# Clean-up of module constants, an unused prefetch helper, the shared output-projection helpers and the pooling mixer's semaphore list

A Trainium2 kernel in raw Bass, reviewed for correctness before it was run.

## The reference

~~~python
import math
import jax, jax.numpy as jnp
from jax import lax
import numpy as np
D_MODEL = 1024
BATCH = 1
SEQ = 256
DEPTH = 4
N_MIXERS = 3
N_LAYERS_A = (DEPTH + 2) // 3
N_LAYERS_B = (DEPTH + 1) // 3
N_LAYERS_C = DEPTH // 3
DEEPNORM_ALPHA = (2.0 * DEPTH) ** 0.25
DEEPNORM_BETA = (8.0 * DEPTH) ** -0.25
LN_EPS = 1e-5
F32 = jnp.float32
GDN_HEADS = 8
GDN_HEAD_DIM = 128
GDN_WIDTH = GDN_HEADS * GDN_HEAD_DIM
GDN_CONV = 5
GDN_CHUNK = 64
GDN_IN = 4 * GDN_WIDTH + 4 * GDN_HEADS
ATT_HEADS = 16
ATT_KV_HEADS = 4
ATT_HEAD_DIM = 64
ATT_GROUP = ATT_HEADS // ATT_KV_HEADS
ATT_WINDOW = 128
ATT_QBLOCK = 128
ATT_KSPAN = ATT_QBLOCK + 2 * ATT_WINDOW
ATT_IN = (ATT_HEADS + 2 * ATT_KV_HEADS) * ATT_HEAD_DIM
REL_BUCKETS = 32
REL_MAX_DIST = 128
POOL_WINDOWS = (2, 4, 8, 16)
POOL_GROUPS = len(POOL_WINDOWS)
POOL_GROUP_DIM = D_MODEL // POOL_GROUPS
N_EXPERTS = 16
N_EXPERT_GROUPS = 4
EXPERTS_PER_GROUP = N_EXPERTS // N_EXPERT_GROUPS
TOP_K = 2
EXPERT_DIM = 512
MOE_BLOCK = 256
kernel_name = "hybrid_gdn_swa_pool_moe_encoder"
def _layer_norm(x, g, b):
    xf = x.astype(F32)
    mu = jnp.mean(xf, -1, keepdims=True)
    xc = xf - mu
    var = jnp.mean(xc * xc, -1, keepdims=True)
    return (xc * lax.rsqrt(var + LN_EPS) * g.astype(F32) + b.astype(F32)).astype(x.dtype)
def _l2norm(t):
    tf = t.astype(F32)
    return tf * lax.rsqrt(jnp.sum(tf * tf, -1, keepdims=True) + 1e-6)
def _depthwise_conv_centred(u, w):
    k = w.shape[0]
    return lax.conv_general_dilated(
        u, w[:, None, :], window_strides=(1,), padding=[(k // 2, k // 2)],
        dimension_numbers=("NWC", "WIO", "NWC"), feature_group_count=u.shape[-1])
def _chunk_gated_delta(q, k, v, g, beta):
    b, s, h, dk = q.shape
    dv = v.shape[-1]
    c = GDN_CHUNK
    n = s // c
    def to_chunks(t):
        t = t.astype(F32).reshape((b, n, c, h) + t.shape[3:])
        return jnp.moveaxis(t, 3, 1)
    q, k, v, g, beta = (to_chunks(t) for t in (q, k, v, g, beta))
    G = jnp.cumsum(g, axis=-1)
    idx = jnp.arange(c)
    incl = idx[:, None] >= idx[None, :]
    strict = idx[:, None] > idx[None, :]
    gamma = jnp.exp(jnp.where(incl, G[..., :, None] - G[..., None, :], -jnp.inf))
    kk = jnp.einsum("bhntd,bhnsd->bhnts", k, k)
    m = jnp.where(strict, kk * gamma, 0.0) * beta[..., :, None]
    tri = m + jnp.eye(c, dtype=F32)
    rhs = jnp.concatenate([v * beta[..., None], k * (beta * jnp.exp(G))[..., None]], axis=-1)
    sol = lax.linalg.triangular_solve(tri, rhs, left_side=True, lower=True, unit_diagonal=True)
    u, w = sol[..., :dv], sol[..., dv:]
    aqk = jnp.einsum("bhntd,bhnsd->bhnts", q, k) * gamma
    qd = q * jnp.exp(G)[..., None]
    kd = k * jnp.exp(G[..., -1:] - G)[..., None]
    dend = jnp.exp(G[..., -1])
    def step(state, inp):
        u_c, w_c, aqk_c, qd_c, kd_c, d_c = inp
        v_new = u_c - jnp.einsum("bhck,bhkv->bhcv", w_c, state)
        o_c = jnp.einsum("bhck,bhkv->bhcv", qd_c, state) + jnp.einsum("bhts,bhsv->bhtv", aqk_c, v_new)
        state = state * d_c[..., None, None] + jnp.einsum("bhck,bhcv->bhkv", kd_c, v_new)
        return state, o_c
    xs = tuple(jnp.moveaxis(t, 2, 0) for t in (u, w, aqk, qd, kd, dend))
    _, o = lax.scan(step, jnp.zeros((b, h, dk, dv), F32), xs)
    return jnp.transpose(o, (1, 0, 3, 2, 4)).reshape(b, s, h, dv)
def gated_deltanet_mixer(x, w_in, conv_w, a_log, dt_bias, norm_w, w_out):
    b, s, _ = x.shape
    proj = x @ w_in
    qkv = jax.nn.silu(_depthwise_conv_centred(proj[..., :3 * GDN_WIDTH], conv_w))
    z = proj[..., 3 * GDN_WIDTH:4 * GDN_WIDTH].reshape(b, s, GDN_HEADS, GDN_HEAD_DIM)
    gates = proj[..., 4 * GDN_WIDTH:].reshape(b, s, 4, GDN_HEADS).astype(F32)
    q, k, v = (t.reshape(b, s, GDN_HEADS, GDN_HEAD_DIM) for t in jnp.split(qkv, 3, axis=-1))
    q = _l2norm(q) * GDN_HEAD_DIM ** -0.5
    k = _l2norm(k)
    decay = -jnp.exp(a_log.astype(F32)) * jax.nn.softplus(gates[:, :, 0:2] + dt_bias.astype(F32))
    beta = jax.nn.sigmoid(gates[:, :, 2:4])
    o_fwd = _chunk_gated_delta(q, k, v, decay[:, :, 0], beta[:, :, 0])
    flip = lambda t: jnp.flip(t, axis=1)
    o_bwd = flip(_chunk_gated_delta(flip(q), flip(k), flip(v), flip(decay[:, :, 1]), flip(beta[:, :, 1])))
    o = o_fwd + o_bwd
    o = o * lax.rsqrt(jnp.mean(o * o, -1, keepdims=True) + 1e-6) * norm_w.astype(F32) * jax.nn.silu(z.astype(F32))
    return o.reshape(b, s, GDN_WIDTH).astype(x.dtype) @ w_out
def _t5_bucket(rel):
    half = REL_BUCKETS // 2
    max_exact = half // 2
    n = jnp.abs(rel)
    large = max_exact + (jnp.log(jnp.maximum(n, 1).astype(F32) / max_exact)
                         / math.log(REL_MAX_DIST / max_exact) * (half - max_exact)).astype(jnp.int32)
    large = jnp.minimum(large, half - 1)
    return (rel > 0).astype(jnp.int32) * half + jnp.where(n < max_exact, n, large)
def windowed_gqa_mixer(x, w_in, sink, rel_bias, w_out):
    b, s, _ = x.shape
    qw = ATT_HEADS * ATT_HEAD_DIM
    kw = ATT_KV_HEADS * ATT_HEAD_DIM
    proj = x @ w_in
    q = (proj[..., :qw] * ATT_HEAD_DIM ** -0.5).reshape(b, s, ATT_KV_HEADS, ATT_GROUP, ATT_HEAD_DIM)
    k = proj[..., qw:qw + kw].reshape(b, s, ATT_KV_HEADS, ATT_HEAD_DIM)
    v = proj[..., qw + kw:].reshape(b, s, ATT_KV_HEADS, ATT_HEAD_DIM)
    pad = ((0, 0), (ATT_WINDOW, ATT_WINDOW), (0, 0), (0, 0))
    kp = jnp.pad(k, pad)
    vp = jnp.pad(v, pad)
    rel = jnp.arange(ATT_KSPAN)[None, :] - ATT_WINDOW - jnp.arange(ATT_QBLOCK)[:, None]
    in_window = jnp.abs(rel) <= ATT_WINDOW
    bias = jnp.transpose(rel_bias[_t5_bucket(rel)], (2, 0, 1)).astype(F32)
    bias = bias.reshape(ATT_KV_HEADS, ATT_GROUP, ATT_QBLOCK, ATT_KSPAN)
    sink_l = sink.astype(F32).reshape(ATT_KV_HEADS, ATT_GROUP)[None, :, :, None]
    def block(j):
        start = j * ATT_QBLOCK
        qj = lax.dynamic_slice_in_dim(q, start, ATT_QBLOCK, axis=1)
        kj = lax.dynamic_slice_in_dim(kp, start, ATT_KSPAN, axis=1)
        vj = lax.dynamic_slice_in_dim(vp, start, ATT_KSPAN, axis=1)
        logits = jnp.einsum("bqgrd,bkgd->bgrqk", qj, kj, preferred_element_type=F32) + bias
        kpos = start - ATT_WINDOW + jnp.arange(ATT_KSPAN)
        valid = in_window & ((kpos >= 0) & (kpos < s))[None, :]
        logits = jnp.where(valid, logits, -jnp.inf)
        mx = jnp.maximum(jnp.max(logits, -1), sink_l)
        p = jnp.exp(logits - mx[..., None])
        den = jnp.sum(p, -1) + jnp.exp(sink_l - mx)
        o = jnp.einsum("bgrqk,bkgd->bqgrd", p / den[..., None], vj.astype(F32))
        return o.reshape(b, ATT_QBLOCK, qw).astype(x.dtype)
    o = lax.map(block, jnp.arange(s // ATT_QBLOCK))
    o = jnp.moveaxis(o, 0, 1).reshape(b, s, qw)
    return o @ w_out
def multiscale_pool_mixer(x, w_in, w_group, scale, w_out):
    b, s, _ = x.shape
    u = (x @ w_in).astype(F32).reshape(b, s, POOL_GROUPS, POOL_GROUP_DIM)
    csum = jnp.pad(jnp.cumsum(u, axis=1), ((0, 0), (1, 0), (0, 0), (0, 0)))
    pos = jnp.arange(s)
    mixed = []
    for gi, win in enumerate(POOL_WINDOWS):
        lo = jnp.clip(pos - win // 2, 0, s)
        hi = jnp.clip(pos + win - win // 2, 0, s)
        cs = csum[:, :, gi]
        mean = (jnp.take(cs, hi, axis=1) - jnp.take(cs, lo, axis=1)) / (hi - lo).astype(F32)[None, :, None]
        mixed.append(mean - u[:, :, gi])
    m = jnp.stack(mixed, axis=2)
    y = jnp.einsum("bsgc,gcd->bsgd", m, w_group.astype(F32)).reshape(b, s, D_MODEL) * scale.astype(F32)
    return y.astype(x.dtype) @ w_out
def grouped_moe(x, router_w, router_b, w_gate, w_up, w_down):
    b, s, d = x.shape
    t = b * s
    xf = x.reshape(t, d)
    scores = jax.nn.sigmoid(jnp.dot(xf, router_w, preferred_element_type=F32))
    biased = (scores + router_b.astype(F32)).reshape(t, N_EXPERT_GROUPS, EXPERTS_PER_GROUP)
    group_score = jnp.sum(lax.top_k(biased, TOP_K)[0], axis=-1)
    group = jnp.argmax(group_score, axis=-1)
    in_group = biased[jnp.arange(t), group]
    _, local = lax.top_k(in_group, TOP_K)
    expert = group[:, None] * EXPERTS_PER_GROUP + local
    gate = jnp.take_along_axis(scores, expert, axis=1)
    gate = gate / jnp.sum(gate, -1, keepdims=True)
    n_assign = t * TOP_K
    e_flat = expert.reshape(n_assign)
    order = jnp.argsort(e_flat)
    e_sorted = e_flat[order]
    tok_sorted = order // TOP_K
    gate_sorted = gate.reshape(n_assign)[order]
    counts = jnp.zeros((N_EXPERTS,), jnp.int32).at[e_flat].add(1)
    starts = jnp.cumsum(counts) - counts
    padded = (counts + MOE_BLOCK - 1) // MOE_BLOCK * MOE_BLOCK
    pends = jnp.cumsum(padded)
    pstarts = pends - padded
    dest = pstarts[e_sorted] + jnp.arange(n_assign) - starts[e_sorted]
    n_blocks = -(-n_assign // MOE_BLOCK) + N_EXPERTS
    row_tok = jnp.full((n_blocks * MOE_BLOCK,), t, jnp.int32).at[dest].set(tok_sorted)
    block_expert = jnp.minimum(
        jnp.sum((jnp.arange(n_blocks) * MOE_BLOCK)[:, None] >= pends[None, :], -1), N_EXPERTS - 1)
    x_rows = jnp.concatenate([xf, jnp.zeros((1, d), xf.dtype)])[row_tok].reshape(n_blocks, MOE_BLOCK, d)
    def expert_block(args):
        xr, e = args
        hdn = jax.nn.silu(xr @ w_gate[e]) * (xr @ w_up[e])
        return hdn @ w_down[e]
    y_rows = lax.map(expert_block, (x_rows, block_expert)).reshape(n_blocks * MOE_BLOCK, d)
    contrib = y_rows[dest] * gate_sorted[:, None].astype(x.dtype)
    out = jax.ops.segment_sum(contrib, tok_sorted, num_segments=t)
    return out.reshape(b, s, d)
def setup_inputs(seed: int = 0) -> dict:
    key = jax.random.key(seed)
    ks = jax.random.split(key, 24)
    nrm = lambda k, shape, sc: jax.random.normal(k, shape, jnp.float32) * sc
    x = nrm(ks[0], (BATCH, SEQ, D_MODEL), 1.0)
    a_w_in = nrm(ks[1], (N_LAYERS_A, D_MODEL, GDN_IN), D_MODEL ** -0.5)
    a_conv = nrm(ks[2], (N_LAYERS_A, GDN_CONV, 3 * GDN_WIDTH), GDN_CONV ** -0.5)
    a_A_log = jnp.log(jax.random.uniform(ks[3], (N_LAYERS_A, 2, GDN_HEADS), jnp.float32, 1.0, 16.0))
    dt = jnp.exp(jax.random.uniform(ks[4], (N_LAYERS_A, 2, GDN_HEADS), jnp.float32,
                                    math.log(1e-3), math.log(1e-1)))
    a_dt_bias = dt + jnp.log(-jnp.expm1(-dt))
    a_norm_w = 1.0 + nrm(ks[5], (N_LAYERS_A, GDN_HEAD_DIM), 0.02)
    a_w_out = nrm(ks[6], (N_LAYERS_A, GDN_WIDTH, D_MODEL), GDN_WIDTH ** -0.5 * DEEPNORM_BETA)
    b_w_in = nrm(ks[7], (N_LAYERS_B, D_MODEL, ATT_IN), D_MODEL ** -0.5)
    b_sink = nrm(ks[8], (N_LAYERS_B, ATT_HEADS), 1.0)
    b_w_out = nrm(ks[9], (N_LAYERS_B, ATT_HEADS * ATT_HEAD_DIM, D_MODEL),
                  (ATT_HEADS * ATT_HEAD_DIM) ** -0.5 * DEEPNORM_BETA)
    rel_bias = nrm(ks[10], (REL_BUCKETS, ATT_HEADS), 0.5)
    c_w_in = nrm(ks[11], (N_LAYERS_C, D_MODEL, D_MODEL), D_MODEL ** -0.5)
    c_w_group = nrm(ks[12], (N_LAYERS_C, POOL_GROUPS, POOL_GROUP_DIM, POOL_GROUP_DIM), POOL_GROUP_DIM ** -0.5)
    c_scale = 1.0 + nrm(ks[13], (N_LAYERS_C, D_MODEL), 0.1)
    c_w_out = nrm(ks[14], (N_LAYERS_C, D_MODEL, D_MODEL), D_MODEL ** -0.5 * DEEPNORM_BETA)
    router_w = nrm(ks[15], (D_MODEL, N_EXPERTS), D_MODEL ** -0.5)
    router_b = nrm(ks[16], (N_EXPERTS,), 0.01)
    moe_w_gate = nrm(ks[17], (DEPTH, N_EXPERTS, D_MODEL, EXPERT_DIM), D_MODEL ** -0.5)
    moe_w_up = nrm(ks[18], (DEPTH, N_EXPERTS, D_MODEL, EXPERT_DIM), D_MODEL ** -0.5)
    moe_w_down = nrm(ks[19], (DEPTH, N_EXPERTS, EXPERT_DIM, D_MODEL), EXPERT_DIM ** -0.5 * DEEPNORM_BETA)
    ln_g = 1.0 + nrm(ks[20], (DEPTH, 2, D_MODEL), 0.02)
    ln_b = nrm(ks[21], (DEPTH, 2, D_MODEL), 0.02)
    return {"x": x, "a_w_in": a_w_in, "a_conv": a_conv, "a_A_log": a_A_log, "a_dt_bias": a_dt_bias,
            "a_norm_w": a_norm_w, "a_w_out": a_w_out, "b_w_in": b_w_in, "b_sink": b_sink,
            "b_w_out": b_w_out, "rel_bias": rel_bias, "c_w_in": c_w_in, "c_w_group": c_w_group,
            "c_scale": c_scale, "c_w_out": c_w_out, "router_w": router_w, "router_b": router_b,
            "moe_w_gate": moe_w_gate, "moe_w_up": moe_w_up, "moe_w_down": moe_w_down,
            "ln_g": ln_g, "ln_b": ln_b}
def reference(x, a_w_in, a_conv, a_A_log, a_dt_bias, a_norm_w, a_w_out, b_w_in, b_sink, b_w_out,
              rel_bias, c_w_in, c_w_group, c_scale, c_w_out, router_w, router_b,
              moe_w_gate, moe_w_up, moe_w_down, ln_g, ln_b):
    for i in range(DEPTH):
        kind, j = i % N_MIXERS, i // N_MIXERS
        if kind == 0:
            h = gated_deltanet_mixer(x, a_w_in[j], a_conv[j], a_A_log[j], a_dt_bias[j], a_norm_w[j], a_w_out[j])
        elif kind == 1:
            h = windowed_gqa_mixer(x, b_w_in[j], b_sink[j], rel_bias, b_w_out[j])
        else:
            h = multiscale_pool_mixer(x, c_w_in[j], c_w_group[j], c_scale[j], c_w_out[j])
        x = _layer_norm(DEEPNORM_ALPHA * x + h, ln_g[i, 0], ln_b[i, 0])
        f = grouped_moe(x, router_w, router_b, moe_w_gate[i], moe_w_up[i], moe_w_down[i])
        x = _layer_norm(DEEPNORM_ALPHA * x + f, ln_g[i, 1], ln_b[i, 1])
    return x
_drawn_inputs = setup_inputs
def setup_inputs(seed=0):
    import zlib
    import numpy as np
    out = dict(_drawn_inputs(seed))
    spreads = {}
    factors = {'a_norm_w': 3.199, 'b_sink': 8.0}
    for name, (base, spread) in spreads.items():
        noise = np.random.default_rng([zlib.crc32(name.encode()), seed]).standard_normal(out[name].shape)
        drawn = base * np.exp(spread * noise) if base else spread * noise
        out[name] = __import__('jax').numpy.asarray(drawn.astype(out[name].dtype))
    for name, factor in factors.items():
        out[name] = (out[name] * factor).astype(out[name].dtype)
    return out
~~~

## The kernel before

This version passed the check below.

Parts that the change does not touch are left out, as marked.

~~~python
import concourse.bass as bass
from concourse import mybir
from contextlib import ExitStack
F32 = mybir.dt.float32
I32 = mybir.dt.int32
U8 = mybir.dt.uint8
ALU = mybir.AluOpType
ACT = mybir.ActivationFunctionType
AX = mybir.AxisListType
P = 128
D = 1024
SEQ = 256
NT = SEQ // P
NC = D // P
HALF = 512
DEPTH = 4
ALPHA = (2.0 * DEPTH) ** 0.25
LN_EPS = 1e-5
NE = 16
NG = 4
EPG = NE // NG
FF = 512
NF = FF // P
SLOTS = 64
PASSES = -(-SEQ // SLOTS)
EXPERT_PAIRS = NE // 2
GH = 8
NQ = 6
TAPS = 5
LEVELS = 7
BIG = 1e30
AH, KVH, AD = 16, 4, 64
AIN = (AH + 2 * KVH) * AD
WINDOW = 128
SPAN = 3 * P
NBUCKET = 32
TROW = 512
POOL = (2, 4, 8, 16)
class Sem:
    def __init__(self, nc, ctx, name):
        self.h = ctx.enter_context(nc.semaphore(name))
        self.base = 0
    def at(self, n):
        return self.base + n
    def close(self, n):
        self.base += n
def bc(ap, axis, n):
    dims = [list(x) for x in ap.ap]
    dims.insert(axis, [0, n])
    return bass.AP(ap.tensor, ap.offset, dims)
def reversed_blocks(ap, blocks):
    return bass.AP(ap.tensor, ap.offset + P - 1, [list(ap.ap[0]), [P, blocks], [-1, P]])
SHARED = {"att_" + a: "gdn_" + g for a, g in (
    ("head_ready", "own_ready"), ("scores_done", "tr_done"), ("maxed", "rn_ready"), ("probs_raw", "norm_ready"),
    ("probs_ready", "vb_ready"), ("turned", "nt_done"), ("pt_ready", "nt_ready"), ("o_done", "kk_done"),
    ("o_ready", "nm_ready"), ("chain", "gate_chain"), ("ones_row", "gates_done"), ("tabled", "shifted"))}
SHARED.update({"pool_chain": "gdn_gate_chain", "pool_padded": "gdn_nmT_done", "pool_mixed": "gdn_mt_ready",
               "pool_grouped": "gdn_aq_ready", "pool_u_done": "gdn_grow_done"})
class Core:
    def __init__(self, nc, ctx, ins):
        self.nc, self.ctx, self.ins = nc, ctx, ins
        sb = lambda name, shape, dt=F32: ctx.enter_context(nc.sbuf_tensor(name, shape, dt))
        self.X = sb("X", [P, NT, D])
        self.XT = sb("XT", [P, NC, SEQ])
        self.LN = sb("LN", [P, 2 * D])
        self.WGU = [sb(f"WGU{b}", [P, NC, 2, FF]) for b in range(2)]
        self.WD = [sb(f"WD{b}", [P, NF, D]) for b in range(2)]
        self.M = sb("M", [P, 16384])
        self.SC = sb("SC", [P, 2656])
        self.RW = sb("RW", [P, NC, NE])
        self.RB = sb("RB", [P, NE])
        self.LNT = sb("LNT", [P, P])
        self.C = sb("C", [P, CONST_COLS])
        self.MASK = sb("MASK", [P, LEVELS * 6 * P], U8)
        self.small = sb("small", [P, 440])
        self.maxcnt = sb("maxcnt", [P, 1], I32)
        self.bank = [ctx.enter_context(nc.psum_tensor(f"bank{i}", [P, HALF], F32)) for i in range(8)]
        c = self.C
# ... lines 79 to 85 left out
        self.earlier = c[:, 1216:1344]
        self.staged = self.WGU[0].rearrange("p a b c -> p (a b c)")[:, 0:LEVELS * 3 * 64]
        self.norms_raw = self.WGU[0].rearrange("p a b c -> p (a b c)")[:, 2048:2048 + P]
        self.sems = {}
    def sem(self, name):
        name = SHARED.get(name, name)
        if name not in self.sems:
            self.sems[name] = Sem(self.nc, self.ctx, name)
        return self.sems[name]
CONST_COLS = 1344
def load_inputs(k, first_loads):
    nc, ins = k.nc, k.ins
    with nc.Block() as block:
# ... lines 99 to 101 left out
        def _(sp):
# ... lines 103 to 105 left out
            sp.dma_start(k.RW[:], ins["router_w"].rearrange("(k p) e -> p k e", p=P)).then_inc(router.h, 16)
            sp.dma_start(k.RB[:], bass.AP(ins["router_b"].tensor, 0, [[0, P], [1, NE]])).then_inc(router.h, 16)
            for j, name in enumerate(("ln_g", "ln_b")):
                sp.dma_start(k.norms_raw[64 * j:64 * j + 64, :], ins[name].rearrange("l w (c p) -> (l w c) p", p=P)) \
# ... lines 110 to 120 left out
        turned.close(NT)
def transpose_x(k, source, done, ready=None):
    for t in range(NT):
        if ready is not None:
            ready(t)
        for c in range(NC):
            last = k.nc.tensor.transpose(k.bank[4 + c // 2][:, (c % 2) * SEQ + t * P:(c % 2) * SEQ + t * P + P],
                                         source[:, t, c * P:c * P + P], k.ident)
        last.then_inc(done[t].h, 1)
def gate_up_loaded(k, pre, b=""):
    return [k.sem(f"{pre}gu_loaded{b}_{half}") for half in ("lo", "hi")]
def load_gate_up_half(k, eng, layer, e, to, loaded, half):
    rows = slice(half * NC // 2, (half + 1) * NC // 2)
    for j, name in enumerate(("moe_w_gate", "moe_w_up")):
        w = k.ins[name].rearrange("l e a b -> (l e) a b")[bass.ds(layer * NE + e, 1)].rearrange("o (k p) n -> p (o k) n", p=P)
        eng.dma_start(to[:, rows, j, :], w[:, rows, :]).then_inc(loaded[half].h, 16)
def load_gate_up(k, eng, layer, e, to, loaded):
    for half in range(2):
        load_gate_up_half(k, eng, layer, e, to, loaded, half)
def load_down(k, eng, layer, e, to, loaded):
    w = k.ins["moe_w_down"].rearrange("l e a b -> (l e) a b")[bass.ds(layer * NE + e, 1)]
    eng.dma_start(to[:, :, :], w.rearrange("o (k p) n -> p (o k) n", p=P)).then_inc(loaded.h, 16)
def third_buffers(k):
    return (k.M[:, 0:8192].rearrange("p (c j n) -> p c j n", c=NC, j=2),
            [k.M[:, 8192 + 4096 * b:12288 + 4096 * b].rearrange("p (f n) -> p f n", f=NF) for b in range(2)])
def prefetch_first_pair(k, eng, layer):
    for b in range(2):
        load_gate_up(k, eng, layer, b, k.WGU[b], gate_up_loaded(k, "", b))
        load_down(k, eng, layer, b, k.WD[b], k.sem(f"wd_loaded{b}"))
def prefetch_third(k, eng, layer):
    gu, wd = third_buffers(k)
    load_gate_up(k, eng, layer, 2, gu, gate_up_loaded(k, "third_"))
    for b in range(2):
        load_down(k, eng, layer, 2 + b, wd[b], k.sem("third_wd_loaded0" if b == 0 else "third_wd_loaded1"))
def load_norm(k, eng, layer, which):
    for j, name in enumerate(("ln_g", "ln_b")):
        row = k.ins[name][layer, which]
        eng.dma_start(k.LN[:, j * D:(j + 1) * D], bass.AP(row.tensor, row.offset, [[0, P], [1, D]])).then_inc(k.sem("ln_loaded").h, 16)
def keep_clock(k, n, bank=7):
    for _ in range(n):
        k.nc.tensor.matmul(k.bank[bank][:, :], k.ident, k.C[:, 0:HALF], start=True, stop=True)
def warm_table(k, function):
    k.nc.scalar.activation(k.small[:, 31:32], k.ident[:, 0:1], function)
def norm(k, layer, which, last=False, more_loads=None):
    nc = k.nc
    gain, shift = k.LN[:, 0:D], k.LN[:, D:2 * D]
    stats = k.small[:, 0:24]
    mv = k.small[:, 24:28]
    rstd = k.small[:, 28:30]
    shifted = k.small[:, 30:31]
    XN = k.SC[:, 0:2048].rearrange("p (t n) -> p t n", t=NT)
    column = lambda shift, c: k.LNT[:, 64 * shift + (2 * layer + which) * NC + c:64 * shift + (2 * layer + which) * NC + c + 1]
    with nc.Block() as block:
        ln_loaded, var_ready, sqrt_done, scale_ready, xn_ready, x_ready, turned, xt_ready, stored, chain = (
# ... lines 175 to 180 left out
        def _(sp):
            if more_loads is not None:
                more_loads(sp)
            if last:
# ... lines 185 to 233 left out
        def _(pe):
            if not last:
                keep_clock(k, 7)
                transpose_x(k, XN, [turned] * NT, lambda t: pe.wait_ge(xn[t].h, xn[t].at(1)))
            if which == 1 and not last:
                keep_clock(k, 3, 0)
            if which == 0 and not last:
                if layer == 0:
                    pe.wait_ge(k.sem("router_loaded").h, 32)
                for c in range(NC):
                    pe.wait_ge(xt_ready.h, xt_ready.at(c + 1))
                    for t in range(NT):
                        nc.tensor.matmul(k.bank[t][:, 0:NE], k.XT[:, c, t * P:(t + 1) * P], k.RW[:, c, :],
                                         start=(c == 0), stop=(c == NC - 1))
        ln_loaded.close(32)
        var_ready.close(NT)
        sqrt_done.close(NT)
        x_ready.close(NT)
        for s in (scale_ready, *xn):
            s.close(1)
        if last:
            stored.close(32)
        else:
            turned.close(NT)
            xt_ready.close(NC)
def residual(k):
    for t in range(NT):
        for h in range(2):
            last = k.nc.tensor.matmul(k.bank[2 * t + h][:, :], k.alphaI, k.X[:, t, h * HALF:(h + 1) * HALF],
                                      start=True, stop=False, skip_group_check=True)
    return last
def project_out(k, w_loaded, count, WO, ready=None):
    nc = k.nc
    if ready is not None:
        ready()
    residual(k)
    w_loaded()
    for t in range(NT):
        for h in range(2):
            for c in range(NC):
                last = nc.tensor.matmul(k.bank[2 * t + h][:, :], k.XT[:, c, t * P:(t + 1) * P],
                                        WO[:, c, h * HALF:(h + 1) * HALF], start=False, stop=(c == NC - 1),
                                        skip_group_check=True)
    return last
def moe_tables(k):
    sm, sc = k.small, k.SC
    r = {}
    r["pos"] = sm[:, 32:32 + NT * NE].rearrange("p (t e) -> p t e", t=NT)
    r["gate"] = sm[:, 32 + NT * NE:32 + 2 * NT * NE].rearrange("p (t e) -> p t e", t=NT)
    r["both"] = sm[:, 32:32 + 2 * NT * NE].rearrange("p (q e) -> p q e", e=NE)
    r["own"] = sm[:, 320:328].rearrange("p (q o) -> p q o", o=2)
    r["XG"] = sc[:, 0:1024].rearrange("p (c s) -> p c s", c=NC)
    r["sel"] = sc[:, 1024:1280].rearrange("p (t s) -> p t s", t=NT)
    r["gsel"] = sc[:, 1280:1536].rearrange("p (t s) -> p t s", t=NT)
    r["selT"] = sc[:, 1536:1792]
    r["H"] = sc[:, 1792:2048]
    r["HT"] = sc[:, 2048:2304].rearrange("p (j c s) -> p j c s", j=2, c=2)
    r["Y"] = k.XT[:].rearrange("p c t -> p (c t)")[:, 0:1024]
    return r
def route(k, layer):
    nc = k.nc
    T = moe_tables(k)
# ... lines 296 to 301 left out
    with nc.Block() as block:
# ... lines 303 to 305 left out
        def _(pe):
# ... lines 307 to 309 left out
            m = mask.rearrange("p (t e) -> p t e", t=NT)
            nc.tensor.matmul(k.bank[6][:, 0:NE], k.strict, m[:, 0, :], start=True, stop=True)
            nc.tensor.matmul(k.bank[6][:, NE:2 * NE], k.ones, m[:, 0, :], start=True, stop=False)
            nc.tensor.matmul(k.bank[6][:, NE:2 * NE], k.strict, m[:, 1, :], start=False, stop=True)
            nc.tensor.matmul(k.bank[6][:, 2 * NE:3 * NE], k.ones, m[:, 0, :], start=True, stop=False)
            nc.tensor.matmul(k.bank[6][:, 2 * NE:3 * NE], k.ones, m[:, 1, :], start=False, stop=True).then_inc(placed.h, 1)
            keep_clock(k, 4)
        @block.scalar
        def _(act):
            for t in range(NT):
                last = nc.scalar.activation(score[:, t * NE:(t + 1) * NE], k.bank[t][:, 0:NE], ACT.Sigmoid)
            last.then_inc(scored.h, 1)
        @block.vector
        def _(dve):
# ... lines 324 to 341 left out
            link(nc.vector.tensor_tensor(biased.rearrange("p (t e) -> p t e", t=NT), score.rearrange("p (t e) -> p t e", t=NT),
                                         bc(k.RB[:, :], 1, NT), ALU.add))
            rank(biased, NT * NG, top.rearrange("p (g i) -> p g i", i=4))
            link(nc.vector.tensor_scalar(top, top, 1.5, None, ALU.is_lt))
            link(nc.vector.tensor_tensor(mask, top, biased, ALU.mult))
# ... lines 347 to 354 left out
            link(nc.vector.reciprocal(den, den))
            link(nc.vector.tensor_tensor(T["gate"], gated.rearrange("p (t e) -> p t e", t=NT), bc(den, 2, NE), ALU.mult))
            dve.wait_ge(placed.h, placed.at(1))
            m3 = mask.rearrange("p (t e) -> p t e", t=NT)
            link(nc.vector.scalar_tensor_tensor(T["pos"], k.bank[6][:, 0:2 * NE].rearrange("p (t e) -> p t e", t=NT),
                                                1.0, m3, ALU.add, ALU.mult))
            link(nc.vector.tensor_scalar_add(T["pos"], T["pos"], -1.0))
            link(nc.vector.tensor_reduce(cnt[:, 0:1], k.bank[6][:, 2 * NE:3 * NE], AX.X, ALU.max))
            link(nc.vector.tensor_copy(k.maxcnt[:], cnt[:, 0:1]))
            chain.close(n[0])
        for s in (scored, masked, placed):
            s.close(1)
class ExpertLoop:
# ... lines 368 to 416 left out
    def gate_up(self, pe, n, b):
# ... lines 418 to 421 left out
        for kk in range(NC):
            if kk % (NC // 2) == 0:
                half = loaded[kk // (NC // 2)]
                pe.wait_ge(half.h, half.at(count))
            for c in range(2):
                last = k.nc.tensor.matmul(k.bank[6][64 * c:64 * c + 64, :], self.T["XG"][:, kk, 64 * b:64 * b + 64],
# ... lines 428 to 443 left out
    def down(self, pe, n, b):
        k = self.k
        pe.wait_ge(self.ht_ready.h, self.ht_ready.at(2 * n + b + 1))
        weights, loaded, count = self.down_weights(n, b)
        pe.wait_ge(loaded.h, count)
        if b == 1:
            pe.wait_ge(self.y_ready.h, self.y_ready.at(2 * n + 1))
# ... lines 451 to 495 left out
    def close(self, n):
# ... lines 497 to 505 left out
        for s in gate_up_loaded(self.k, "third_"):
            s.close(32)
def over_expert_pairs(eng, step):
    step(0, True, False)
    step(1, False, False)
# ... lines 511 to 513 left out
def experts(k, layer, next_loads=None):
    nc = k.nc
    L = ExpertLoop(k, "moe_", third=True)
# ... lines 517 to 584 left out
def experts_overflow(k, layer):
    nc = k.nc
    L = ExpertLoop(k, "more_")
    L.gu_loaded = [gate_up_loaded(k, "more_", b) for b in range(2)]
    L.wd_loaded = [k.sem(f"more_wd_loaded{b}") for b in range(2)]
    moved = k.sem("more_moved")
    def over_passes(eng, step, before=None):
        more = eng.value_load(k.maxcnt[0:1, 0:1], min_val=0, max_val=SEQ)
        with eng.If(more > SLOTS):
            with eng.Fori(0, PASSES - 1) as q:
                if before is not None:
                    before(q)
                with eng.Fori(0, EXPERT_PAIRS) as i:
                    step(q * EXPERT_PAIRS + i, i)
    with nc.Block() as block:
        @block.sync
        def _(sp):
            def step(n, i):
                sp.wait_ge(L.combined.h, n + 1)
                for b in range(2):
                    load_gate_up(k, sp, layer, 2 * i + b, k.WGU[b], L.gu_loaded[b])
                    load_down(k, sp, layer, 2 * i + b, k.WD[b], L.wd_loaded[b])
            over_passes(sp, step)
        @block.tensor
# ... lines 609 to 628 left out
        def _(pool):
            pool.sem_inc(L.combined.h, 1)
        @block.vector
        def _(dve):
            def before(q):
                nc.vector.tensor_scalar_add(L.T["pos"], L.T["pos"], -float(SLOTS)).then_inc(moved.h, 1)
                dve.wait_ge(moved.h, q + 1)
                nc.vector.memset(k.small[:, 329:330], 0.0)
            def step(n, i):
                dve.wait_ge(L.combined.h, n + 1)
                L.select(dve, n, i)
                for b in range(2):
                    L.hidden(dve, n, b)
                    L.copy_y(dve, n, b)
            over_passes(dve, step, before)
def clear_overflow(k, block):
    @block.gpsimd
    def _(pool):
        for name, sem in k.sems.items():
            if name.startswith("more_"):
                pool.sem_clear(sem.h)
def project_and_close(k, WO, w_sem, w_count, layer, loads=None):
    with k.nc.Block() as block:
        @block.sync
        def _(sp):
            load_norm(k, sp, layer, 0)
            if loads is not None:
                loads(sp)
        @block.tensor
        def _(pe):
            project_out(k, lambda: pe.wait_ge(w_sem.h, w_sem.at(w_count)), w_count, WO)
def pool_first_loads(k, j):
    def go(sp):
        sp.dma_start(k.M[:, 0:8192].rearrange("p (c n) -> p c n", c=NC),
                     k.ins["c_w_in"][j].rearrange("(c p) n -> p c n", p=P)).then_inc(k.sem("mix_in_loaded").h, 16)
        sp.dma_start(k.M[:, 8192:16384].rearrange("p (c n) -> p c n", c=NC),
                     k.ins["c_w_out"][j].rearrange("(c p) n -> p c n", p=P)).then_inc(k.sem("mix_out_loaded").h, 16)
    return go
def pool_mixer(k, j, layer):
    nc = k.nc
    WI = k.M[:, 0:8192].rearrange("p (c n) -> p c n", c=NC)
    WO = k.M[:, 8192:16384].rearrange("p (c n) -> p c n", c=NC)
    WG = k.LN[:, 0:2048].rearrange("p (g c n) -> p g c n", g=4, c=2)
    share = k.SC[:, 0:1024].rearrange("p (w t) -> p w t", w=4)
    EDGE = 8
    W = SEQ + 2 * EDGE
    buf = [k.SC[:, 1024 + 544 * i:1568 + 544 * i].rearrange("p (c w) -> p c w", c=2) for i in range(3)]
    scale = k.small[:, 330:338]
    mix = k.WD[1].rearrange("p f n -> p (f n)")[:, 0:2048].rearrange("p (c t) -> p c t", c=NC)
    w_in, w_out = k.sem("mix_in_loaded"), k.sem("mix_out_loaded")
    with nc.Block() as block:
        side, u_done, padded, chain, mixed, grouped = (k.sem(n) for n in (
            "pool_side_loaded", "pool_u_done", "pool_padded", "pool_chain", "pool_mixed", "pool_grouped"))
        @block.sync
        def _(sp):
            sp.dma_start(WG, k.ins["c_w_group"][j].rearrange("g (c p) n -> p g c n", p=P)).then_inc(side.h, 16)
            sp.dma_start(k.SC[:, 0:1024], bass.AP(k.ins["const_shares"].tensor, 0, [[0, P], [1, 1024]])).then_inc(side.h, 16)
            with nc.allow_non_contiguous_dma(reason="a kilofloat of scales, once"):
                sp.dma_start(scale, k.ins["c_scale"][j].rearrange("(c p) -> p c", p=P)).then_inc(side.h, 16)
            for b in range(2):
                load_gate_up(k, sp, layer, b, k.WGU[b], gate_up_loaded(k, "", b))
            load_down(k, sp, layer, 0, k.WD[0], k.sem("wd_loaded0"))
        @block.tensor
        def _(pe):
            pe.wait_ge(w_in.h, w_in.at(16))
            for g in range(4):
                for c in range(2):
                    for kk in range(NC):
                        last = nc.tensor.matmul(k.bank[g][:, c * SEQ:(c + 1) * SEQ], WI[:, kk, (2 * g + c) * P:(2 * g + c + 1) * P],
                                                k.XT[:, kk, :], start=(kk == 0), stop=(kk == NC - 1))
                last.then_inc(u_done.h, 1)
            pe.wait_ge(side.h, side.at(48))
            for g in range(4):
                pe.wait_ge(mixed.h, mixed.at(g + 1))
                for c in range(2):
                    for kk in range(2):
                        last = nc.tensor.matmul(k.bank[4 + g][:, c * SEQ:(c + 1) * SEQ], WG[:, g, kk, c * P:(c + 1) * P],
                                                mix[:, 2 * g + kk, :], start=(kk == 0), stop=(kk == 1))
                last.then_inc(grouped.h, 1)
        @block.scalar
        def _(act):
            act.wait_ge(side.h, side.at(48))
            for g in range(4):
                act.wait_ge(grouped.h, grouped.at(g + 1))
                for c in range(2):
                    nc.scalar.mul(k.XT[:, 2 * g + c, :], k.bank[4 + g][:, c * SEQ:(c + 1) * SEQ], scale[:, 2 * g + c:2 * g + c + 1])
        @block.vector
        def _(dve):
# ... lines 717 to 723 left out
            link(nc.vector.memset(u[:, :, EDGE + SEQ:W], 0.0))
            dve.wait_ge(side.h, side.at(48))
            for g, win in enumerate(POOL):
                if g:
                    dve.wait_ge(mixed.h, mixed.at(g))
                dve.wait_ge(u_done.h, u_done.at(g + 1))
                link(nc.vector.tensor_copy(u[:, :, EDGE:EDGE + SEQ], k.bank[g][:, :].rearrange("p (c t) -> p c t", c=2)))
                a, back, fore, lo, hi = u, 1, 0, 1, W
                to, half = 1, 1
                while True:
                    b = buf[to]
                    link(nc.vector.tensor_tensor(b[:, :, lo:hi], a[:, :, lo - back:hi - back], a[:, :, lo + fore:hi + fore], ALU.add))
                    a, to = b, 3 - to
                    half *= 2
                    if half == win:
                        break
                    back = fore = half // 2
                    lo, hi = lo + back, hi - fore
                b = buf[to]
                link(nc.vector.tensor_tensor(b[:, :, EDGE:EDGE + SEQ], a[:, :, EDGE:EDGE + SEQ], bc(share[:, g, :], 1, 2), ALU.mult))
                nc.vector.tensor_tensor(mix[:, 2 * g:2 * g + 2, :], b[:, :, EDGE:EDGE + SEQ], u[:, :, EDGE:EDGE + SEQ],
                                        ALU.subtract).then_inc(mixed.h, 1)
            chain.close(n[0])
        side.close(48)
        u_done.close(4)
        mixed.close(4)
        grouped.close(4)
    project_and_close(k, WO, w_out, 16, layer, lambda sp: load_down(k, sp, layer, 1, k.WD[1], k.sem("wd_loaded1")))
    w_in.close(16)
    w_out.close(16)
def attention_first_loads(k, j):
    def go(sp):
        sp.dma_start(k.M[:, 0:NC * AIN].rearrange("p (c n) -> p c n", c=NC),
                     k.ins["b_w_in"][j].rearrange("(c p) n -> p c n", p=P)).then_inc(k.sem("mix_in_loaded").h, 16)
    return go
def attention(k, j, layer):
    nc = k.nc
    WA = k.M[:, 0:NC * AIN].rearrange("p (c n) -> p c n", c=NC)
    QT = k.M[:, 12288:14336].rearrange("p (c t) -> p c t", c=8)
    KT = k.M[:, 14336:15360].rearrange("p (g t) -> p g t", g=KVH)
    V = k.M[:, 15360:15872].rearrange("p (t n) -> p t n", t=NT)
    WO = k.M[:, 0:8192].rearrange("p (c n) -> p c n", c=NC)
    w_in, w_out = k.sem("mix_in_loaded"), k.sem("mix_out_loaded")
    sc = k.SC
    hot, table = sc[0:NBUCKET + 1, 0:TROW], sc[0:AH, 512:512 + TROW]
    relb = sc[0:NBUCKET + 1, 1024:1024 + AH]
    nsink = k.small[:, 330:346]
    GR = AH // KVH
    dram = k.ins["bias_table"]
    spare = k.WGU[1].rearrange("p c j n -> p (c j n)")
    BIAS = spare[:, 0:AH * SPAN]
    with nc.Block() as block:
        side, ones_row, tabled, table_copied, table_out, q_done, kv_done, bias_loaded = (k.sem(n) for n in (
            "att_side_loaded", "att_ones_row", "att_tabled", "att_table_copied", "att_table_out", "att_q_done", "att_kv_done",
            "att_bias_loaded"))
        @block.sync
        def _(sp):
            sp.wait_ge(ones_row.h, ones_row.at(1))
            sp.dma_start(relb[0:NBUCKET, :], k.ins["rel_bias"]).then_inc(side.h, 16)
            sp.dma_start(hot, k.ins["const_hot"]).then_inc(side.h, 16)
            sp.dma_start(nsink, bass.AP(k.ins["b_sink"].tensor, j * AH, [[0, P], [1, AH]])).then_inc(side.h, 16)
            sp.wait_ge(table_copied.h, table_copied.at(1))
            sp.dma_start(dram, table).then_inc(table_out.h, 16)
            sp.wait_ge(table_out.h, table_out.at(16))
            for g in range(KVH):
                src = bass.AP(dram.tensor, g * GR * TROW + 1, [[1, P], [TROW, GR], [1, SPAN]])
                to = BIAS[:, g * GR * SPAN:(g + 1) * GR * SPAN].rearrange("p (h m) -> p h m", h=GR)
                sp.dma_start(to, src).then_inc(bias_loaded.h, 16)
            load_gate_up(k, sp, layer, 0, k.WGU[0], gate_up_loaded(k, "", 0))
            for b in range(2):
                load_down(k, sp, layer, b, k.WD[b], k.sem(f"wd_loaded{b}"))
        @block.tensor
        def _(pe):
            pe.wait_ge(w_in.h, w_in.at(16))
            for c in range(8):
# ... lines 799 to 803 left out
                if c == 1:
                    pe.wait_ge(side.h, side.at(48))
                    nc.tensor.matmul(k.bank[7][0:AH, :], relb, hot, start=True, stop=True).then_inc(tabled.h, 1)
            for c in range(2):
# ... lines 808 to 828 left out
        def _(dve):
            nc.vector.memset(relb[NBUCKET:NBUCKET + 1, :], 1.0).then_inc(ones_row.h, 1)
            dve.wait_ge(side.h, side.at(48))
            nc.vector.tensor_scalar_mul(nsink, nsink, -1.0)
            dve.wait_ge(tabled.h, tabled.at(1))
            nc.vector.tensor_copy(table, k.bank[7][0:AH, :]).then_inc(table_copied.h, 1)
            dve.wait_ge(kv_done.h, kv_done.at(1))
            nc.vector.tensor_copy(V, k.bank[6][:, :])
        side.close(48)
        table_out.close(16)
        q_done.close(5)
        for s in (ones_row, tabled, table_copied, kv_done):
            s.close(1)
    UNITS = 2 * GR // 2 * NT
    QP = spare[:, 6144:7168].rearrange("p (c t) -> p c t", c=4)
    KP = spare[:, 7168:7680].rearrange("p (g t) -> p g t", g=2)
    VP = spare[:, 7680:7936].rearrange("p (t n) -> p t n", t=NT)
    LG = [sc[:, 512 * u:512 * u + 512].rearrange("p (s m) -> p s m", s=2) for u in range(2)]
    PT = [sc[:, 1024 + 512 * u:1536 + 512 * u].rearrange("p (s c q) -> p s c q", s=2, c=NT) for u in range(2)]
# ... lines 848 to 850 left out
    with nc.Block() as block:
# ... lines 852 to 855 left out
        def _(sp):
            sp.dma_start(WO, k.ins["b_w_out"][j].rearrange("(c p) n -> p c n", p=P)).then_inc(w_out.h, 16)
        @block.tensor
        def _(pe):
# ... lines 860 to 920 left out
        PER = 1 + UNITS * 5
        @block.vector
        def _(dve):
            with dve.Fori(0, KVH // 2) as i:
# ... lines 925 to 928 left out
                dve.wait_ge(chain.h, chain.at(PER * i + 1))
                count = [1]
                def signal(ins):
                    count[0] += 1
                    ins.then_inc(chain.h, 1)
                def link(ins):
                    signal(ins)
                    dve.wait_ge(chain.h, chain.at(PER * i + count[0]))
                def maxima(u):
                    g, pr, t = place(u)
# ... lines 939 to 953 left out
                def keep(u):
                    g, pr, t = place(u)
                    dve.wait_ge(o_done.h, o_done.at(UNITS * i + u + 1))
                    nc.vector.tensor_scalar(k.XT[:, bass.ds(4 * i + 2 * g + pr, 1), t * P:(t + 1) * P].rearrange("p o t -> p (o t)"),
                                            reversed_blocks(k.bank[6 + u % 2][:, 0:P], 1).rearrange("p o q -> p (o q)"), 1.0, None, ALU.mult) \
                        .then_inc(o_ready.h, 1)
                maxima(0)
                maxima(1)
                for u in range(UNITS):
                    divide(u)
                    if u + 2 < UNITS:
                        maxima(u + 2)
                    if u >= 1:
                        keep(u - 1)
                keep(UNITS - 1)
                assert count[0] == PER
        chain.close(PER * KVH // 2)
        for s in (scores_done, maxed, probs_raw, probs_ready, turned, pt_ready, o_done, o_ready):
            s.close(UNITS * KVH // 2)
        head_ready.close(KVH // 2)
    bias_loaded.close(16 * KVH)
    project_and_close(k, WO, w_out, 16, layer, lambda sp: load_gate_up(k, sp, layer, 1, k.WGU[1], gate_up_loaded(k, "", 1)))
    w_in.close(16)
    w_out.close(16)
PAIRS = GH // 2
SYS = 8
FIRST = [(r, x, 4 * r + 2 * x + r) for r in range(2) for x in range(2)]
SECOND = [(r, x, 4 * r + 2 * x + 1 - r) for r in range(2) for x in range(2)]
def gdn_first_loads(k, j):
    def go(sp):
        T = gdn_tiles(k)
        side = k.sem("gdn_side_loaded")
        sp.dma_start(T["GW"], k.ins["a_w_in"][j][:, 4 * D:4 * D + 32].rearrange("(c p) n -> p c n", p=P)).then_inc(side.h, 16)
        for name, tile, n in (("a_A_log", T["alog"], 16), ("a_dt_bias", T["dt"], 16)):
            sp.dma_start(tile, bass.AP(k.ins[name].tensor, j * n, [[0, P], [1, n]])).then_inc(side.h, 16)
        sp.dma_start(T["taps_raw"], bass.AP(k.ins["a_conv"].tensor, j * TAPS * 3 * D, [[P, TAPS * 3 * GH], [1, P]])).then_inc(side.h, 16)
        for x in range(2):
            load_head(k, sp, j, x, x)
    return go
def gdn_tiles(k):
    M, SC, LN = k.M, k.SC, k.LN
    r = {}
    r["WH"] = [M[:, 3072 * x:3072 * x + 3072].rearrange("p (c j n) -> p c j n", c=NC, j=3) for x in range(2)]
    r["WZ"] = k.WGU[1].rearrange("p c j n -> p (c j n)").rearrange("p (c n) -> p c n", c=NC)
    r["Z"] = M[:, 6144:8192].rearrange("p (t n) -> p t n", t=NT)
    A = M[:, 8192:16384]
# ... lines 1000 to 1009 left out
    r["VK"] = LN[:, 0:512]
    spare = k.WD[1].rearrange("p f n -> p (f n)")
    r["O"] = spare[:, 1024:1536]
    r["ZT"] = spare[:, 1536:2048]
    r["NW"] = spare[:, 2048:2176]
    r["WO2"] = k.WD[0].rearrange("p f n -> p (f n)")[:, 0:2048]
    r["S"] = r["MT"][:, 0:512]
    r["PAD"] = [a.rearrange("p (j n) -> p j n", j=3) for a in (LN[:, 1024:1804], spare[:, 0:780])]
# ... lines 1018 to 1031 left out
def load_head(k, eng, j, h, x):
    T = gdn_tiles(k)
    w = k.ins["a_w_in"][j]
    for part in range(3):
        eng.dma_start(T["WH"][x][:, :, part, :], w[:, bass.ds(part * D + h * P, P)].rearrange("(c p) n -> p c n", p=P)) \
           .then_inc(k.sem(f"gdn_head_loaded{x}").h, 16)
def gdn_gates(k, j):
    nc = k.nc
    T = gdn_tiles(k)
    GS, tmp, tmp2 = T["GS"], T["tmp"], T["tmp2"]
    q = lambda i: GS[:, 32 * i:32 * i + 32]
    by_chunk = lambda ap: ap.rearrange("p (c n) -> p c n", c=NT)
    inner = lambda ap: ap.rearrange("p (n c) -> p c n", c=NT)
    w_in = k.sem("mix_in_loaded")
    with nc.Block() as block:
        side, gates_done, shifted, soft, betas, g_ready, sums_done, taps_turned, chain, achain = (
            k.sem("gdn_" + n) for n in ("side_loaded", "gates_done", "shifted", "soft", "betas", "g_ready", "sums_done",
                                        "taps_turned", "gate_chain", "gate_act_chain"))
# ... lines 1050 to 1060 left out
        def _(pe):
            for piece in project_head(k, pe, 0, 0, (4, 3)):
                piece()
            pe.wait_ge(side.h, side.at(64))
            for t in range(NT):
                for c in range(NC):
# ... lines 1067 to 1084 left out
        def _(act):
            n = [0]
            def link(ins):
                n[0] += 1
                ins.then_inc(achain.h, 1)
                act.wait_ge(achain.h, achain.at(n[0]))
            act.wait_ge(side.h, side.at(64))
            act.wait_ge(shifted.h, shifted.at(1))
            link(nc.scalar.activation(tmp2, tmp2, ACT.Exp, scale=-1.0))
# ... lines 1094 to 1133 left out
def project_head(k, pe, p, x, banks=(7, 6)):
    T = gdn_tiles(k)
# ... lines 1136 to 1150 left out
def gdn_heads(k, j, layer):
    nc = k.nc
    T = gdn_tiles(k)
# ... lines 1154 to 1180 left out
    CF = 1 + 3 * TAPS
    LV = LEVELS - 1
    with nc.Block() as block:
        def wait(eng, name, p, per=1, nth=None):
            eng.wait_ge(s[name].h, s[name].at(per * p + (per if nth is None else nth)))
        def over_pairs(eng, prologue, body):
            prologue()
            with eng.Fori(0, PAIRS - 2) as p:
# ... lines 1189 to 1192 left out
        def _(sp):
# ... lines 1194 to 1200 left out
            w = k.ins["a_w_out"][j].rearrange("(c p) n -> p c n", p=P)
            sp.dma_start(k.M[:, 0:6144].rearrange("p (c n) -> p c n", c=6), w[:, 0:6, :]).then_inc(w_out.h, 16)
            sp.dma_start(T["WO2"].rearrange("p (c n) -> p c n", c=2), w[:, 6:8, :]).then_inc(w_out.h, 16)
            load_gate_up(k, sp, layer, 0, k.WGU[0], gate_up_loaded(k, "", 0))
            wait(sp, "z_done", PAIRS - 1)
# ... lines 1206 to 1216 left out
        def _(pe):
# ... lines 1218 to 1249 left out
            def body(p, nxt, nxt2):
                late = project_head(k, pe, nxt, 1) if nxt is not None else []
                early = project_head(k, pe, nxt2, 0) if nxt2 is not None else []
                gate = project_z(p, nxt)
                def fill(pieces, count=1):
                    for _ in range(count):
                        if pieces:
# ... lines 1257 to 1417 left out
        def _(dve):
# ... lines 1419 to 1480 left out
            def body(p, nxt, nxt2):
                n = [0]
                CB = 3
                steps = []
                if nxt is not None:
                    steps = convolve(nxt, 0) + convolve(nxt, 1)
                def ahead(count):
                    for _ in range(count):
                        if steps:
# ... lines 1490 to 1599 left out
def deltanet(k, j, layer):
    nc = k.nc
    T = gdn_tiles(k)
# ... lines 1603 to 1606 left out
    with nc.Block() as block:
# ... lines 1608 to 1612 left out
        def _(pe):
# ... lines 1614 to 1619 left out
            pe.wait_ge(copied.h, copied.at(4))
            pe.wait_ge(w_out.h, w_out.at(32))
            for t in range(NT):
                for h in range(2):
# ... lines 1624 to 1654 left out
def _constants():
# ... lines 1656 to 1671 left out
    f[:, 1216:1344] = np.tile((ji % 4) < (ji // 4), 8)
# ... lines 1673 to 1691 left out
_INS = ["x", "a_w_in", "a_conv", "a_A_log", "a_dt_bias", "a_norm_w", "a_w_out", "b_w_in", "b_sink", "b_w_out",
        "rel_bias", "c_w_in", "c_w_group", "c_scale", "c_w_out", "router_w", "router_b",
        "moe_w_gate", "moe_w_up", "moe_w_down", "ln_g", "ln_b"]
def kernel(**inputs):
# ... lines 1696 to 1704 left out
    for name, a in named.items():
        arrays[name] = a
        ins[name] = nc.dram_tensor(name, a.shape, mb.dt.from_np(a.dtype), kind="ExternalInput").ap()
    ins["out"] = nc.dram_tensor("y", (1, 256, 1024), mb.dt.float32, kind="ExternalOutput").ap()
    ins["bias_table"] = nc.dram_tensor("bias_table", (16, 512), mb.dt.float32, kind="Internal").ap()
# ... lines 1710 to 1713 left out
~~~

## The change

The revision tidies the encoder kernel without altering the work it issues. It drops module constants and a prefetch helper that nothing needs any longer, and removes a pooling semaphore with its alias. It also narrows `project_out` and `project_and_close`: the caller hands over the weight semaphore, the helper waits for its one load of 16, and the follow-on loads become a required argument. The engine programs should come out the same as before.

~~~diff
--- before.py
+++ after.py
@@ -13,26 +13,21 @@
 NT = SEQ // P
 NC = D // P
 HALF = 512
 DEPTH = 4
-ALPHA = (2.0 * DEPTH) ** 0.25
 LN_EPS = 1e-5
 NE = 16
 NG = 4
-EPG = NE // NG
 FF = 512
 NF = FF // P
 SLOTS = 64
 PASSES = -(-SEQ // SLOTS)
 EXPERT_PAIRS = NE // 2
 GH = 8
-NQ = 6
 TAPS = 5
 LEVELS = 7
-BIG = 1e30
 AH, KVH, AD = 16, 4, 64
 AIN = (AH + 2 * KVH) * AD
-WINDOW = 128
 SPAN = 3 * P
 NBUCKET = 32
 TROW = 512
 POOL = (2, 4, 8, 16)
@@ -53,9 +48,9 @@
 SHARED = {"att_" + a: "gdn_" + g for a, g in (
     ("head_ready", "own_ready"), ("scores_done", "tr_done"), ("maxed", "rn_ready"), ("probs_raw", "norm_ready"),
     ("probs_ready", "vb_ready"), ("turned", "nt_done"), ("pt_ready", "nt_ready"), ("o_done", "kk_done"),
     ("o_ready", "nm_ready"), ("chain", "gate_chain"), ("ones_row", "gates_done"), ("tabled", "shifted"))}
-SHARED.update({"pool_chain": "gdn_gate_chain", "pool_padded": "gdn_nmT_done", "pool_mixed": "gdn_mt_ready",
+SHARED.update({"pool_chain": "gdn_gate_chain", "pool_mixed": "gdn_mt_ready",
                "pool_grouped": "gdn_aq_ready", "pool_u_done": "gdn_grow_done"})
 class Core:
     def __init__(self, nc, ctx, ins):
         self.nc, self.ctx, self.ins = nc, ctx, ins
@@ -142,12 +137,8 @@
     eng.dma_start(to[:, :, :], w.rearrange("o (k p) n -> p (o k) n", p=P)).then_inc(loaded.h, 16)
 def third_buffers(k):
     return (k.M[:, 0:8192].rearrange("p (c j n) -> p c j n", c=NC, j=2),
             [k.M[:, 8192 + 4096 * b:12288 + 4096 * b].rearrange("p (f n) -> p f n", f=NF) for b in range(2)])
-def prefetch_first_pair(k, eng, layer):
-    for b in range(2):
-        load_gate_up(k, eng, layer, b, k.WGU[b], gate_up_loaded(k, "", b))
-        load_down(k, eng, layer, b, k.WD[b], k.sem(f"wd_loaded{b}"))
 def prefetch_third(k, eng, layer):
     gu, wd = third_buffers(k)
     load_gate_up(k, eng, layer, 2, gu, gate_up_loaded(k, "third_"))
     for b in range(2):
@@ -261,14 +252,12 @@
         for h in range(2):
             last = k.nc.tensor.matmul(k.bank[2 * t + h][:, :], k.alphaI, k.X[:, t, h * HALF:(h + 1) * HALF],
                                       start=True, stop=False, skip_group_check=True)
     return last
-def project_out(k, w_loaded, count, WO, ready=None):
+def project_out(k, pe, w_loaded, WO):
     nc = k.nc
-    if ready is not None:
-        ready()
     residual(k)
-    w_loaded()
+    pe.wait_ge(w_loaded.h, w_loaded.at(16))
     for t in range(NT):
         for h in range(2):
             for c in range(NC):
                 last = nc.tensor.matmul(k.bank[2 * t + h][:, :], k.XT[:, c, t * P:(t + 1) * P],
@@ -646,18 +635,17 @@
     def _(pool):
         for name, sem in k.sems.items():
             if name.startswith("more_"):
                 pool.sem_clear(sem.h)
-def project_and_close(k, WO, w_sem, w_count, layer, loads=None):
+def project_and_close(k, WO, w_loaded, layer, loads):
     with k.nc.Block() as block:
         @block.sync
         def _(sp):
             load_norm(k, sp, layer, 0)
-            if loads is not None:
-                loads(sp)
+            loads(sp)
         @block.tensor
         def _(pe):
-            project_out(k, lambda: pe.wait_ge(w_sem.h, w_sem.at(w_count)), w_count, WO)
+            project_out(k, pe, w_loaded, WO)
 def pool_first_loads(k, j):
     def go(sp):
         sp.dma_start(k.M[:, 0:8192].rearrange("p (c n) -> p c n", c=NC),
                      k.ins["c_w_in"][j].rearrange("(c p) n -> p c n", p=P)).then_inc(k.sem("mix_in_loaded").h, 16)
@@ -676,10 +664,10 @@
     scale = k.small[:, 330:338]
     mix = k.WD[1].rearrange("p f n -> p (f n)")[:, 0:2048].rearrange("p (c t) -> p c t", c=NC)
     w_in, w_out = k.sem("mix_in_loaded"), k.sem("mix_out_loaded")
     with nc.Block() as block:
-        side, u_done, padded, chain, mixed, grouped = (k.sem(n) for n in (
-            "pool_side_loaded", "pool_u_done", "pool_padded", "pool_chain", "pool_mixed", "pool_grouped"))
+        side, u_done, chain, mixed, grouped = (k.sem(n) for n in (
+            "pool_side_loaded", "pool_u_done", "pool_chain", "pool_mixed", "pool_grouped"))
         @block.sync
         def _(sp):
             sp.dma_start(WG, k.ins["c_w_group"][j].rearrange("g (c p) n -> p g c n", p=P)).then_inc(side.h, 16)
             sp.dma_start(k.SC[:, 0:1024], bass.AP(k.ins["const_shares"].tensor, 0, [[0, P], [1, 1024]])).then_inc(side.h, 16)
@@ -747,9 +735,9 @@
         side.close(48)
         u_done.close(4)
         mixed.close(4)
         grouped.close(4)
-    project_and_close(k, WO, w_out, 16, layer, lambda sp: load_down(k, sp, layer, 1, k.WD[1], k.sem("wd_loaded1")))
+    project_and_close(k, WO, w_out, layer, lambda sp: load_down(k, sp, layer, 1, k.WD[1], k.sem("wd_loaded1")))
     w_in.close(16)
     w_out.close(16)
 def attention_first_loads(k, j):
     def go(sp):
@@ -971,9 +959,9 @@
         for s in (scores_done, maxed, probs_raw, probs_ready, turned, pt_ready, o_done, o_ready):
             s.close(UNITS * KVH // 2)
         head_ready.close(KVH // 2)
     bias_loaded.close(16 * KVH)
-    project_and_close(k, WO, w_out, 16, layer, lambda sp: load_gate_up(k, sp, layer, 1, k.WGU[1], gate_up_loaded(k, "", 1)))
+    project_and_close(k, WO, w_out, layer, lambda sp: load_gate_up(k, sp, layer, 1, k.WGU[1], gate_up_loaded(k, "", 1)))
     w_in.close(16)
     w_out.close(16)
 PAIRS = GH // 2
 SYS = 8
~~~

## The check

The check is the build for the chip, then a run in the instruction-level simulator with its race detector on. The run must end, and the outputs must be finite and agree with the reference within bounds. The ways it can end:

A. it passes
B. a data race: two accesses to the same memory (SBUF, PSUM or DRAM) that nothing orders, a PSUM bank conflict among them
C. a semaphore race: a wait that different increments can meet, or an increment or clear that is not ordered with a wait and can change what the wait sees
D. deadlock or hang: instructions wait on each other for ever, whether the build finds the cycle, the simulator stops, or the run times out
E. NaN or inf turns up in an output or on the way
F. wrong values: finite, but they differ from the reference by more than the check allows
G. a read of memory that was never written or still holds another tile's data, or an access out of bounds
H. the build refuses the kernel: no space, an operand or instruction that the hardware rules do not allow, or a check of the builder such as low-precision accumulation
I. the chip stops the program with an error

## The review, before the run

The version before passed, so the question is whether any emitted instruction, wait or semaphore changes, or whether a removed name is still used.

**Output projection.** The old code called `w_loaded()`, a lambda over `pe.wait_ge(w_sem.h, w_sem.at(w_count))` with `w_count` 16. The new code writes `pe.wait_ge(w_loaded.h, w_loaded.at(16))` at the same place, after `residual(k)` and before the first accumulating matmul.

- Both callers pass `w_out`, which is `k.sem("mix_out_loaded")`. It is a `Sem`, so `.h` and `.at` exist.
- In the pooling layer one DMA in `pool_first_loads` raises it by 16. In the attention layer one DMA of `b_w_out` does. Each is followed by `w_out.close(16)` after the call, so the base is read before it moves, as before.
- The DeltaNet mixer waits for 32 on its own `w_out` and writes its own loop (`pe.wait_ge(w_out.h, w_out.at(32))`). The fixed 16 therefore does not reach it.

**Argument order.** The new signature is `project_and_close(k, WO, w_loaded, layer, loads)`. Both calls read `(k, WO, w_out, layer, lambda sp: ...)`. `loads(sp)` is always a lambda, so dropping the `None` test is safe. The old `ready` argument of `project_out` was never passed by its only visible caller.

**PSUM.** `residual` still opens banks 0 to 3 with `start=True`, and the projection adds with `start=False` in the same order. The mixers' earlier readers of those banks are separated from it by the same blocks as before. Nothing moves.

**Pool semaphore.** `padded` was unpacked from `k.sem` in `pool_mixer`. No visible line increments it, waits on it or closes it.

- The omitted seven lines at the head of the vector program have room for exactly `n`, `link` (four lines), `u = buf[0]` and the left-edge memset. The right-edge memset is visible and goes through `link` on `chain`.
- An increment without a `close` would have left `gdn_nmT_done` ahead of its base for layer 3, yet the earlier version passed.
- The new tuple has five targets and five names in the same order.
- `gdn_nmT_done` keeps its own base. If DeltaNet uses it, layer 0 creates it before the pooling layer runs. If not, one semaphore fewer is allocated.
- `pool_chain`, `pool_mixed`, `pool_grouped` and `pool_u_done` keep their aliases and their closes.

**Removed helper.** `prefetch_first_pair` would load experts 0 and 1 whole. Attention and pooling already load both experts' gate, up and down weights piece by piece. `gdn_heads` already issues `load_gate_up(k, sp, layer, 0, ...)` on the same semaphores. Calling the helper beside any of these would double the counts, so a remaining caller is very unlikely.

**Removed constants.** `ALPHA`, `EPG`, `NQ`, `BIG` and `WINDOW` appear on no visible line except their definitions.

- The residual uses `k.alphaI` from the constant tensor, and routing writes `i=4` as a literal.
- `_constants` is the place that deserves the least trust. It must build the scaled identity and the mask row of `const_hot`, and 35 of its lines are not shown. A use of `ALPHA`, `BIG` or `WINDOW` there would be a NameError while building.
- Its visible line uses bare numbers (`1216:1344`, `np.tile(..., 8)`). `kernel` likewise writes `(1, 256, 1024)` and `(16, 512)` as literals, which suggests that this part does not lean on the module constants.
- `LN_EPS`, `NE`, `NG`, `SPAN` and `TROW`, which visible code needs or may need, stay.

**Unchanged.** Shapes, access patterns, buffers, numerics, DMA order and loop trip counts are untouched. No new read of unwritten memory and no new reuse in flight can arise from these edits.

Chances: A 94%, B 0.5%, C 0.5%, D 0.5%, E 0.3%, F 0.5%, G 0.3%, H 3.2%, I 0.2%.

Forecast: A

## The result

The version passed the check.

## Which parts matter

Each of these was run through the same check:

- the change without its part at lines 265 to 650 (from `def project_out(k, w_loaded, count, WO, ready=None):`) of the kernel before: was refused by the build ("ValueError: Slice must be None, int, slice, DynSlice, or RuntimeValue /   line 965, in attention: project_and_close(k, WO, w_out, layer, lambda sp: load_gate_up(k, sp, layer, 1, k.WGU[1], gate_up_loaded(k, "", 1))) /   line 643, in project_and_close: @block.sync")

## Why

The edit removes text and shortens an interface. It holds if every removed name is unused on the lines that run, and if the two reworked helpers still agree with their callers. The full version was built and passed, so both hold on the paths that run.

**The helpers and their callers.** The old definition was `def project_and_close(k, WO, w_sem, w_count, layer, loads=None):` and the new one is `def project_and_close(k, WO, w_loaded, layer, loads):`. Both call sites now pass `(k, WO, w_out, layer, lambda sp: ...)`.

The run without the definitions' part shows how closely the two are tied. Five positional arguments also fit the old six-parameter form, because `loads` has a default, so Python raised no arity error. By position, `layer` became `w_count`, the lambda became `layer`, and `loads` stayed `None`.

By the code, `load_norm` then evaluated `k.ins[name][layer, which]` with a function as the index; the printed trace stops above that, at the `@block.sync` line in `project_and_close`. The build refused it with "Slice must be None, int, slice, DynSlice, or RuntimeValue", at the call in `attention`. That mixer is layer 1 and so is traced before the pooling layer.

**What the lambda carries.** It loads the second expert's remaining weights: `load_gate_up(..., 1, k.WGU[1], ...)` after attention and `load_down(..., 1, k.WD[1], ...)` after pooling. It must come after the mixer's own block, because attention uses `WGU[1]` as `spare` and pooling keeps `mix` in `WD[1]`. The block boundary before `project_and_close` supplies that order, and the edit leaves it in place. Losing the load silently would leave `wd_loaded1` 16 short, or each of the two `WGU[1]` semaphores 32 short, of what the expert loop would expect (not run).

**The fixed wait.** `pe.wait_ge(w_loaded.h, w_loaded.at(16))` stands where `w_loaded()` stood, after `residual(k)`. Attention and pooling each load `WO` with one DMA that increments by 16, and each calls `w_out.close(16)` afterwards, so `at(16)` is the full count.

DeltaNet loads its output weights in two pieces and waits for 32 in its own code. Sending that weight through the helper with a fixed 16 would let the matmuls start with half the increments outstanding (not run). The Trainium skill's page "DMA: Bandwidth & Descriptors" says that an intermediate semaphore value does not tell which bytes have landed.

**The pooling semaphore.** `padded` has no use on any printed line but its unpacking. The names and the targets were shortened together, from six to five. Dropping only one of the two would have failed at unpacking (not run). `pool_chain`, `pool_mixed`, `pool_grouped` and `pool_u_done` keep their aliases and their `close` calls.

**The removed constants and helper.** A remaining use of `ALPHA`, `EPG`, `NQ`, `BIG`, `WINDOW` or `prefetch_first_pair` on a traced line would have been a NameError. The pass excludes that for the lines that run, the unprinted part of `_constants` included if `kernel` calls it.

**Not settled.** Only the helper part was run left out. No run isolates the constants, the pooling semaphore or the prefetch helper. No listing of the emitted instructions is shown, so their identity before and after is read from the code.

## On a chip

No chip run is shown, so behaviour and timing there stay open. From the code shown, the edit adds no access and weakens no wait, so any doubt about the chip that applied to the earlier version applies equally to this one.

## The review in hindsight

The forecast was right. The step that decided it was comparing the new signature with both calls: "Both calls read `(k, WO, w_out, layer, lambda sp: ...)`". That is the place where the left-out run fails. Counting one DMA of 16 before each call, and finding that DeltaNet waits for 32 in its own loop, closed the risk in the literal wait count.

The review named `_constants` as the least trusted place, for a NameError. That was a fair worry about a removal, and the pass closes it.

One statement went further than the printed lines. The review says DeltaNet waits "on its own `w_out`", but the line that binds that name is not printed, so it could be the same semaphore as `mix_out_loaded`. The conclusion stands either way: the helper is not called there on any printed line, and `at()` adds the base left by earlier `close` calls.

The review did not remark that the old signature would have accepted the new call's five arguments without an arity error. That is the most instructive hazard of this edit.

## What to carry to other kernels

When a positional parameter is removed from a helper, change the definition and every call together, and bind the arguments by hand against both signatures. A default value can let a mismatched call through, so that the error appears later in another function, as it did here in the index inside `load_norm`. When a wait count becomes a literal, count the DMAs behind each semaphore that reaches it, since only the full increment means that the data has landed.
